# A change to a kernel

A Trainium2 kernel in raw Bass. Each change is traced through the code before it is run; then its result is given, and at the end why.

## The inputs

From the reference program:

~~~python
D_MODEL = 1024
BATCH = 1
SEQ = 1024
DEPTH = 1
DEC_BATCH = 8
DEC_SEQ = 8
PAST_LEN = 2048
PAGE_SIZE = 128
HEAD_DIM = 64
N_ATT_HEADS = 12
ATT_WIDTH = N_ATT_HEADS * HEAD_DIM
CONV_WIDTH = D_MODEL - ATT_WIDTH
MIX_WIDTH = ATT_WIDTH + CONV_WIDTH
CONV_K = 31
DILATED_BRANCHES = ((128, 1), (512, 4), (2048, 16))
MAX_WINDOW = 2048
N_BUCKETS = 32
MAX_EXACT = N_BUCKETS // 2
MAX_DISTANCE = 2048
N_MEM = 256
X_HEADS = 4
X_HEAD_DIM = D_MODEL // X_HEADS
D_FF = -(-(8 * D_MODEL) // (3 * 256)) * 256
EPS = 1e-6
ATT_SCALE = HEAD_DIM ** -0.5
X_SCALE = X_HEAD_DIM ** -0.5
kernel_name = 'hybrid_dilated_conformer_decoder_step'
_drawn_inputs = setup_inputs
def setup_inputs(seed: int = 0) -> dict:
    key = jax.random.key(seed)
    ks = jax.random.split(key, 32)
    f32 = jnp.float32
    buf_len = min(MAX_WINDOW, PAST_LEN)
    def nrm(k, shape, scale=1.0):
        return jax.random.normal(k, shape, f32) * scale
    def gain(k, shape):
        return 1.0 + 0.05 * jax.random.normal(k, shape, f32)
    return {
        'x_prompt': nrm(ks[0], (BATCH, SEQ, D_MODEL)),
        'x_sample': nrm(ks[1], (DEC_BATCH, DEC_SEQ, D_MODEL)),
        'mem_prompt': nrm(ks[2], (BATCH, N_MEM, D_MODEL)),
        'cache_win_k': nrm(ks[3], (DEPTH, DEC_BATCH, buf_len, N_ATT_HEADS, HEAD_DIM)),
        'cache_win_v': nrm(ks[4], (DEPTH, DEC_BATCH, buf_len, N_ATT_HEADS, HEAD_DIM)),
        'cache_conv': nrm(ks[5], (DEPTH, DEC_BATCH, CONV_K - 1, CONV_WIDTH), 0.5),
        'cache_mem_k': nrm(ks[6], (DEPTH, DEC_BATCH, N_MEM, X_HEADS, X_HEAD_DIM)),
        'cache_mem_v': nrm(ks[7], (DEPTH, DEC_BATCH, N_MEM, X_HEADS, X_HEAD_DIM)),
        'rpb_table': nrm(ks[8], (N_BUCKETS, N_ATT_HEADS), 0.5),
        'norm_mix_g': gain(ks[9], (DEPTH, D_MODEL)),
        'w_in': nrm(ks[10], (DEPTH, D_MODEL, 3 * ATT_WIDTH + 2 * CONV_WIDTH), D_MODEL ** -0.5),
        'conv_w': nrm(ks[11], (DEPTH, CONV_K, CONV_WIDTH), CONV_K ** -0.5),
        'conv_b': nrm(ks[12], (DEPTH, CONV_WIDTH), 0.02),
        'conv_ln_g': gain(ks[13], (DEPTH, CONV_WIDTH)),
        'conv_ln_b': nrm(ks[14], (DEPTH, CONV_WIDTH), 0.02),
        'w_out': nrm(ks[15], (DEPTH, MIX_WIDTH, D_MODEL), MIX_WIDTH ** -0.5),
        'norm_x_g': gain(ks[16], (DEPTH, D_MODEL)),
        'norm_mem_g': gain(ks[17], (DEPTH, D_MODEL)),
        'w_xq': nrm(ks[18], (DEPTH, D_MODEL, X_HEADS * X_HEAD_DIM), D_MODEL ** -0.5),
        'w_xk': nrm(ks[19], (DEPTH, D_MODEL, X_HEADS * X_HEAD_DIM), D_MODEL ** -0.5),
        'w_xv': nrm(ks[20], (DEPTH, D_MODEL, X_HEADS * X_HEAD_DIM), D_MODEL ** -0.5),
        'w_xo': nrm(ks[21], (DEPTH, X_HEADS * X_HEAD_DIM, D_MODEL), (X_HEADS * X_HEAD_DIM) ** -0.5),
        'norm_ffn_g': gain(ks[22], (DEPTH, D_MODEL)),
        'w_ffn_gate': nrm(ks[23], (DEPTH, D_MODEL, D_FF), D_MODEL ** -0.5),
        'w_ffn_up': nrm(ks[24], (DEPTH, D_MODEL, D_FF), D_MODEL ** -0.5),
        'w_ffn_down': nrm(ks[25], (DEPTH, D_FF, D_MODEL), D_FF ** -0.5),
        'norm_final_g': gain(ks[26], (D_MODEL,)),
    }
def setup_inputs(seed=0):
    import zlib
    import numpy as np
    out = dict(_drawn_inputs(seed))
    spreads = {}
    factors = {'conv_b': 4.631, 'conv_ln_g': 2.787, 'conv_ln_b': 8.0, 'norm_x_g': 8.0}
    for name, (base, spread) in spreads.items():
        noise = np.random.default_rng([zlib.crc32(name.encode()), seed]).standard_normal(out[name].shape)
        drawn = base * np.exp(spread * noise) if base else spread * noise
        out[name] = __import__('jax').numpy.asarray(drawn.astype(out[name].dtype))
    for name, factor in factors.items():
        out[name] = (out[name] * factor).astype(out[name].dtype)
    return out
~~~

## The kernel

This version passes the check below. Parts that the changes do not touch are left out, as marked.

~~~python
import math
from contextlib import ExitStack
import numpy as np
import concourse.bass as bass
from concourse import mybir
F32 = mybir.dt.float32
F32R = mybir.dt.float32r
ALU = mybir.AluOpType
ACT = mybir.ActivationFunctionType
AX = mybir.AxisListType
P = 128
D = 1024
KC = D // P
TP = 1024
NB, NI = 8, 8
TS = NB * NI
T = TP + TS
QT = TP // P
# ... lines 19 to 21 left out
HD, NH = 64, 12
AW = HD * NH
CW = D - AW
# ... lines 25 to 27 left out
NM = 256
XH, XD = 4, 256
FF = 2816
FC = FF // P
# ... lines 32 to 48 left out
    use = n // 2 + 1
# ... lines 50 to 65 left out
def layer_step(nc, A):
    ctx = ExitStack()
    with ctx:
        def sem(name):
            return ctx.enter_context(nc.semaphore(name))
        def sb(name, shape, dt=F32, where=ctx):
            return where.enter_context(nc.sbuf_tensor(name, shape, dt))
        bank = [ctx.enter_context(nc.psum_tensor(f"bank{i}", [P, 512], F32)) for i in range(8)]
# ... lines 74 to 77 left out
        ident = sb("ident", [P, P])
# ... lines 79 to 147 left out
        g_hi = sb("g_hi", [P, KC, T], F32R, s3)
        g_lo = sb("g_lo", [P, KC, T], F32R, s3)
# ... lines 150 to 153 left out
        def norm_tools(where, tag):
            return dict(sq=[sb(f"sq{i}{tag}", [P, T], where=where) for i in range(2)],
                        acc=sb(f"acc{tag}", [P, T], where=where),
                        tmp=[sb(f"tmp{i}{tag}", [P, T], where=where) for i in range(2)],
# ... lines 158 to 160 left out
        tools_x = norm_tools(s3a, "x")
        mn = sb("mn", [P, 2, D], where=s3a)
        m_hi = sb("m_hi", [P, KC, NM], F32R, s3a)
        m_lo = sb("m_lo", [P, KC, NM], F32R, s3a)
        m_kv = [[sb(f"m_kv{i}{e}", [P, NM], where=s3a) for i in range(2)] for e in range(2)]
# ... lines 166 to 171 stand in the diff
        s3c = ExitStack()
        qx = sb("qx", [P, KC, TP], where=s3c)
        xp = [sb(f"xp{i}", [P, NM], where=s3c) for i in range(2)]
        xp_T = [sb(f"xp_T{i}", [P, 2, 512], where=s3c) for i in range(2)]
        xmx = sb("xmx", [P, 2], where=s3c)
        xm = sb("xm", [P, 2], where=s3c)
        xrs = sb("xrs", [P, 2], where=s3c)
# ... lines 179 to 194 stand in the diff
        s4 = ExitStack()
        tools_f = norm_tools(s4, "f")
        act_hi = sb("act_hi", [P, 2, T], F32R, s4)
# ... lines 198 to 206 stand in the diff
        N_XO = N_XQ + KC
        N_FFN = N_XO + KC
# ... lines 209 to 219 left out
        x_loaded = [sem(f"x_loaded{i}") for i in range(2)]
# ... lines 221 to 226 left out
        tick = sem("tick")
# ... lines 228 to 255 left out
        stored = sem("stored")
# ... lines 257 to 277 left out
        xr_turned = sem("xr_turned")
# ... lines 279 to 286 left out
        n_diag = sem("n_diag")
        n_bc = sem("n_bc")
# ... lines 289 to 295 stand in the diff
        m_hi_done = sem("m_hi_done")
        m_lo_done = sem("m_lo_done")
# ... lines 298 to 304 left out
        xs_ready = sem("xs_ready")
# ... lines 306 to 308 left out
        xt_turned = sem("xt_turned")
        xt_done = sem("xt_done")
# ... lines 311 to 325 stand in the diff
        f_gated = sem("f_gated")
        f_hi = sem("f_hi")
        f_lo = sem("f_lo")
        d_ready = sem("d_ready")
        d_added = sem("d_added")
# ... lines 331 to 337 stand in the diff
            return (UNITS[s][1] + 1) * P
        def proj_products(slot, rhs_hi, rhs_lo, groups, banks, chunks=KC):
# ... lines 340 to 351 left out
        for which, last in ((0, 2), (1, 5)):
# ... lines 353 to 361 left out
        def _(sp_):
            def hold(s, value):
                sp_.wait_ge(s, value)
                sp_.sem_inc(tick, 1)
# ... lines 366 to 374 left out
            sp_.dma_start(x_nat[0][:, :], x_p[0:P, :]).then_inc(x_loaded[0], 16)
            sp_.dma_start(g_mix[:, :], A["norm_mix_g"].partition_broadcast(P)).then_inc(gmix_loaded, 16)
            sp_.dma_start(x_nat[1][:, :], x_p[P:2 * P, :]).then_inc(x_loaded[1], 16)
# ... lines 378 to 441 left out
            for b in range(NB):
                sp_.dma_start(A["out_sk"][b, BUF - NI:BUF, :], ks_nat[b * NI:(b + 1) * NI, :]).then_inc(stored, 16)
                sp_.dma_start(A["out_sv"][b, BUF - NI:BUF, :], vs_nat[b * NI:(b + 1) * NI, :]).then_inc(stored, 16)
# ... lines 445 to 448 left out
            def load_tiles(dst, src, row0, t0, t1, arrived):
                for t in range(t0, min(t1, FAR)):
                    part = src[bass.ds(row0 + 256 * t, 256), :].rearrange("(j r) c -> j r c", r=16)[:, 0:8, :]
                    sp_.dma_start(dst[:, t, :], part).then_inc(arrived, 16)
                near = max(t0, FAR)
                if t1 > near:
                    sp_.dma_start(dst[:, near:t1, :],
                                  src[bass.ds(row0 + NEAR0 + (near - FAR) * P, (t1 - near) * P), :]
                                  .rearrange("(t p) c -> p t c", p=P)).then_inc(arrived, 16)
# ... lines 458 to 478 left out
            for h in range(NH):
                sp_.dma_start(d_strip[h * NI:(h + 1) * NI, :],
                              bass.AP(tensor=A["g_scratch"].tensor, offset=h * GL + ZERO - 7,
                                      ap=[[1, NI], [1, BUF + NI]])).then_inc(strip_s, 16)
            load_batch(1, 1)
            with sp_.Fori(0, NB // 2 - 1) as i:
                for p in range(2):
                    load_batch(2 * i + (2 + p), p)
# ... lines 487 to 499 stand in the diff
                sp_.dma_start(w_raw[slot][:, :].rearrange("p (k c) -> p k c", c=P), src)\
                   .then_inc(w_loaded[slot], 16)
            with sp_.Fori(1, KC // 2) as i:
                for c in range(2):
                    load_w_at(N_OUT + c, i, 2, A["w_out"][:, bass.ds((2 * i + c) * P, P)]
# ... lines 505 to 510 left out
            with sp_.Fori(1, KC) as i:
                load_mem_w(i)
            with sp_.Fori(0, KC // 2) as i:
                for c in range(2):
                    load_w_at(N_XQ + c, i, 2, A["w_xq"][:, bass.ds((2 * i + c) * P, P)]
                              .rearrange("(k p) c -> p k c", p=P))
            sp_.wait_ge(m_kv_done, 2 * KC + 2)
# ... lines 518 to 539 stand in the diff
                              .rearrange("(k p) c -> p k c", p=P))
            def load_gate_up(n, i, row_i):
                for k, name in enumerate(("w_ffn_gate", "w_ffn_up") * 2):
                    if i is None:
                        load_w(n + k, w_cols(A[name], (k // 2) * P))
                    else:
                        load_w_at(n + k, i, 6, A[name][:, bass.ds((2 * i + (2 + k // 2)) * P, P)]
                                  .rearrange("(k p) c -> p k c", p=P))
                        copy_rows(i, k)
            def load_down(n, i):
                for k in range(2):
                    if i is None:
                        src = A["w_ffn_down"][(FC - 2) * P:FC * P, k * 512:(k + 1) * 512]
                        slot, use = weight_turn(n + k)
                        sp_.wait_ge(w_ready[slot], use - 1)
                    else:
                        src = A["w_ffn_down"][bass.ds(i * (2 * P), 2 * P), k * 512:(k + 1) * 512]
                        slot, use = weight_turn(n + k, i, 6)
                        hold(w_ready[slot], use - 1)
                    sp_.dma_start(w_raw[slot][:, :].rearrange("p (k c) -> p k c", c=512),
                                  src.rearrange("(k p) c -> p k c", p=P)).then_inc(w_loaded[slot], 16)
# ... lines 561 to 566 left out
            def copy_rows(i, k):
                if not copying[0]:
                    return
                src, dst = ((ck_rows, ok_rows), (cv_rows, ov_rows))[k // 3]
                row0 = i * BUF + (k % 3) * third
                sp_.dma_start(dst[bass.ds(row0, third), :], src[bass.ds(row0 + NI, third), :])\
                   .then_inc(stored, 16)
# ... lines 574 to 578 left out
            with sp_.Fori(NB, FFT - 1) as i:
                load_gate_up(N_FFN + 4, i, None)
                load_down(N_FFN + 8, i)
            load_down(N_FFN + 6 * FFT - 2, None)
            for t in range(QT + 1):
# ... lines 584 to 597 stand in the diff
            pool.memset(ones[:, :], 1.0).then_inc(pool_step, 1)
            pool.memset(eps[:, :], EPS).then_inc(pool_step, 1)
            pool.memset(vec_nat[:, :], 0.0).then_inc(pool_step, 1)
            pool.wait_ge(pool_step, 1)
            pool.affine_select(out=ident[:, :], in_=ident[:, :], compare_op=ALU.not_equal, fill=1.0, base=0,
                               pattern=[[-1, P]], channel_multiplier=1).then_inc(pool_step, 1)
            pool.memset(q_blk[:, :, :, :], 0.0).then_inc(pool_step, 1)
            def split(slot, use, first=False, behind=0):
                pool.wait_ge(w_loaded[slot], 16 * use)
                if not first:
                    pool.wait_ge(w_used[slot], use - 1)
                    pool.sem_inc(tick, 1)
                pool.tensor_copy(w_hi[slot][:, :], w_raw[slot][:, :]).then_inc(w_hi_done, 1)
                pool.wait_ge(w_hi_done, 2 * use + (slot - 1 - behind))
                pool.tensor_tensor(w_lo[slot][:, :], w_raw[slot][:, :], w_hi[slot][:, :].bitcast(F32),
                                   ALU.subtract).then_inc(w_ready[slot], 1)
# ... lines 614 to 618 left out
            with pool.Fori(N_MEM // 2 + 1, N_XQ // 2 + 1) as use:
                for slot in range(2):
                    pool.wait_ge(mw_hi, 2 * use + (slot - 1 - N_MEM))
                    pool.tensor_tensor(w_lo[slot][:, :], w_raw[slot][:, :], w_hi[slot][:, :].bitcast(F32),
                                       ALU.subtract).then_inc(w_ready[slot], 1)
# ... lines 624 to 627 left out
        def _(pe):
# ... lines 629 to 632 left out
            pe.transpose(bank[7][:, 128:152], gain_nat[:, :], ident[0:24, 0:24]).then_inc(vec_turned, 1)
# ... lines 634 to 639 left out
            for t in range(QT + 1):
                rows = P if t < QT else TS
# ... lines 642 to 701 left out
            def scores(pair, s):
                hh, qb = UNITS[s]
                half = slice(HD * hh, HD * hh + HD)
# ... lines 705 to 837 left out
            def back(b0, i=None, alone=False):
                p = b0 % 2
                pe.wait_ge(sx_done, b_at(b0, i, 1, 1))
                for j, (t0, t1) in enumerate(((0, 5), (5, 10), (10, 11))):
                    if j == 0 and b0 > 0:
                        pe.wait_ge(so_done, b_at(b0, i, 4, 0))
                    if j and not alone:
                        pe.wait_ge(sr_done, b_at(b0, i, 3, 3 + j))
                        if j == 2:
                            pe.sem_inc(tick, 1)
# ... lines 848 to 870 left out
            turn_out(NB - 2)
            back(NB - 1, alone=True)
            turn_out(NB - 1)
# ... lines 874 to 886 stand in the diff
                prods = [proj_products(s, *rhs, groups, banks[s]) for s in range(2)]
                ng = len(groups)
                with pe.Fori(0, turns) as i:
# ... lines 890 to 962 left out
            for v in range(XU + 3):
                if v < XU:
# ... lines 965 to 970 left out
                    last.then_inc(xs_ready, 1)
# ... lines 972 to 980 left out
                if v >= 3 and (v - 3) % 4 == 3:
# ... lines 982 to 985 left out
                    for c in range(2):
                        if hf >= 2:
                            pe.wait_ge(xv_lo, 2 * (hf - 2) + c + 1)
                        for m in range(2):
                            last = pe.matmul(bank[4 + 2 * (hf % 2) + c][:, :],
                                             mv_nat[:, m, h * XD + c * P:h * XD + (c + 1) * P],
# ... lines 992 to 1043 stand in the diff
            norm_factors(tools_f, 1)
            pe.wait_ge(n_lo, 3 * KC)
            ffn_prods = [[proj_products(s, g_hi, g_lo, GROUPS, bank[3 * s:3 * s + 3]) for s in range(2)]]
# ... lines 1047 to 1097 left out
        def _(act):
            act.wait_ge(pool_step, 5)
            for t in range(QT + 1):
                p, rows = t % 2, (P if t < QT else TS)
# ... lines 1102 to 1104 left out
                act.activation(x_sc[p][0:rows, :], x_nat[p][0:rows, :], ACT.Square,
                               accum_out=ssq[0:rows, p:p + 1]).then_inc(x_rms, 1)
                act.wait_ge(x_rms, 2 * t + 1)
                act.activation(rms[0:rows, p:p + 1], ssq[0:rows, p:p + 1], ACT.Sqrt, bias=eps[0:rows, 0:1],
                               scale=1.0 / D).then_inc(x_rms, 1)
                for tt in ([t - 1] if t else []) + ([t] if t == QT else []):
                    n = P if tt < QT else TS
                    for j in range(2):
                        act.wait_ge(x_turned, 2 * tt + j + 1)
                        src = bank[3 + 2 * (tt % 2) + j][:, :].rearrange("p (k n) -> p k n", k=4)[:, :, 0:n]
# ... lines 1115 to 1135 left out
            def attend(pair):
                for s in range(SLOTS):
# ... lines 1138 to 1147 left out
                    if s < 16:
# ... lines 1149 to 1152 left out
                        act.activation(sp[s % 2][:, 0:n], sp[s % 2][:, 0:n], ACT.Exp,
                                       bias=nmax[:, s % 2:s % 2 + 1],
                                       accum_out=rsum[:, s % 2:s % 2 + 1]).then_inc(ex_done, 1)
# ... lines 1156 to 1163 left out
            for g, (t0, n) in enumerate(GROUPS):
                act.wait_ge(ln_sums, 3 + g + 1)
                act.activation(ln_sd[:, t0:t0 + n], bank[3 + g][:, 0:n], ACT.Sqrt, bias=eps[:, 0:1],
                               scale=1.0 / CW).then_inc(ln_act, 1)
            for c in range(2):
                for g, (t0, n) in enumerate(GROUPS):
                    act.wait_ge(ln_step, 10 + 3 * c + g + 1)
                    act.activation(ln_sq[:, c, t0:t0 + n], y_conv[:, c, t0:t0 + n], ACT.Identity,
                                   bias=half_vec[:, c, 1:2], scale=half_vec[:, c, 0:1]).then_inc(ln_act, 1)
# ... lines 1173 to 1182 left out
            def softmax(b0, i=None):
                p = b0 % 2
                act.wait_ge(snm_done, s_at(b0, i, 2, 2))
                act.activation(srow[p][:, :], srow[p][:, :], ACT.Exp, bias=snm[:, p:p + 1],
                               accum_out=srs[:, p:p + 1]).then_inc(sx_done, 1)
# ... lines 1188 to 1224 left out
            for t in range(2):
                if t:
                    act.wait_ge(m_step, 2 * t)
                act.activation(tools_x["tmp"][0][:, 0:D], mn[:, t, :], ACT.Square,
                               accum_out=m_ssq[:, t:t + 1]).then_inc(m_step, 1)
# ... lines 1230 to 1239 left out
            def root(tools, turn):
                act.wait_ge(n_sum, turn + 1)
                for a, z, n in ((0, QT, P), (QT, QT + 1, TS)):
                    act.activation(tools["rms"][0:n, a:z], bank[7][0:n, a:z], ACT.Sqrt, bias=eps[0:n, 0:1],
                                   scale=1.0 / D).then_inc(n_rms, 1)
            def hi_part(tools, turn, k):
                    act.wait_ge(n_tmp, 3 * (KC * turn + k + 1))
                    act.activation(g_hi[:, k, :], tools["tmp"][k % 2][:, :], ACT.Copy).then_inc(n_hi, 1)
            squares(tools_x, 0)
            for t in range(2):
                for j in range(2):
                    act.wait_ge(m_turned, 2 * t + j + 1)
                    act.activation(m_hi[:, 4 * j:4 * j + 4, t * P:(t + 1) * P],
                                   (bank[0], bank[1], bank[2], bank[6])[2 * t + j][:, :]
                                   .rearrange("p (k n) -> p k n", k=4), ACT.Copy).then_inc(m_hi_done, 1)
            def mem_w_hi(n):
# ... lines 1256 to 1258 left out
                act.activation(w_hi[slot][:, :], w_raw[slot][:, :], ACT.Copy).then_inc(mw_hi, 1)
# ... lines 1260 to 1266 left out
            for c in range(KC):
                for kv in range(2):
# ... lines 1269 to 1272 left out
                    act.activation(m_kv[c % 2][kv][:, :], bank[kv][:, 0:NM], ACT.Copy).then_inc(m_read, 1)
# ... lines 1274 to 1279 left out
            for v in range(XH * QT + 4):
                if v < XH * QT:
# ... lines 1282 to 1285 left out
                    act.activation(xp[v % 2][:, :], bank[v % 2][:, 0:NM], ACT.Exp, bias=xmx[:, v % 2:v % 2 + 1],
                                   accum_out=xrs[:, v % 2:v % 2 + 1]).then_inc(xe_done, 1)
                if 2 <= v < XH * QT + 2:
# ... lines 1289 to 1293 left out
                    act.activation(xp_T[hf % 2][:, :, (u % 4) * P:(u % 4 + 1) * P],
                                   bank[2 + u % 2][:, 0:NM].rearrange("p (m n) -> p m n", m=2), ACT.Copy)\
                       .then_inc(xt_done, 1)
                if v >= 4 and (v - 4) % 4 == 3:
                    hf = (v - 4) // 4
                    for c in range(2):
                        act.wait_ge(xv_ready, 2 * hf + c + 1)
# ... lines 1301 to 1328 stand in the diff
                hi_part(tools_f, 1, k)
            def tanhs(n, i=None):
# ... lines 1331 to 1345 left out
            def act_hi_parts(i=None):
                if i is not None:
                    act.wait_ge(d_added, 24 * i + 26)
                for ch in range(2):
                    act.wait_ge(f_gated, 3 * ch + 3 if i is None else 6 * i + (6 + 3 * ch + 3))
                    act.activation(act_hi[:, ch, :], gated[:, ch, :], ACT.Copy).then_inc(f_hi, 1)
# ... lines 1352 to 1356 left out
            for k in range(KC):
# ... lines 1358 to 1360 left out
                act.activation(tools_f["sq"][k % 2][:, :], xT[:, k, :], ACT.Square).then_inc(r_squared, 1)
                act.wait_ge(r_squared, 2 * KC + k + 1)
                act.activation(xT[:, k, :], xT[:, k, :], ACT.Copy, scale=gains[:, 2 * KC + k:2 * KC + k + 1])\
                   .then_inc(y_scaled, 1)
            root(tools_f, 2)
# ... lines 1366 to 1376 stand in the diff
        def _(dve):
            def tab(ins):
# ... lines 1379 to 1415 left out
            def lo_part(t):
                n = P if t < QT else TS
                for j in range(2):
                    dve.wait_ge(hi_done, 2 * t + j + 1)
                    src = bank[3 + 2 * (t % 2) + j][:, :].rearrange("p (k n) -> p k n", k=4)[:, :, 0:n]
                    dve.tensor_tensor(h_lo[:, 4 * j:4 * j + 4, t * P:t * P + n], src,
                                      h_hi[:, 4 * j:4 * j + 4, t * P:t * P + n].bitcast(F32),
                                      ALU.subtract).then_inc(lo_done, 1)
            for t in range(QT + 1):
                p, rows = t % 2, (P if t < QT else TS)
                dve.wait_ge(x_rms, 2 * t + 2)
                dve.reciprocal(rinv[0:rows, p:p + 1], rms[0:rows, p:p + 1]).then_inc(x_rinv, 1)
# ... lines 1428 to 1455 left out
            def read_qkv(pair, m):
# ... lines 1457 to 1463 left out
                src = bank[g][:, 0:w]
# ... lines 1465 to 1473 left out
                else:
                    dve.tensor_scalar(q_T[pair.slot][:, t0:TP], src[:, 0:LAST_P], HD ** -0.5, None, ALU.mult)
                    for hh in range(2):
                        half = slice(HD * hh, HD * hh + HD)
# ... lines 1478 to 1481 left out
            def read_kv(pair, j):
# ... lines 1483 to 1489 left out
                dst, new = (v_nat[pair.slot], vs_nat) if j < 3 else (k_nat, ks_nat)
# ... lines 1491 to 1716 left out
                        dve.tensor_tensor(tools["acc"][:, :], tools["acc"][:, :], tools["sq"][s][:, :], ALU.add)\
# ... lines 1718 to 1735 left out
                    dve.scalar_tensor_tensor(out=x if turn == 2 else tools["tmp"][k % 2][:, t0:t0 + n], in0=x,
                                             scalar=gains[:, KC * turn + k:KC * turn + k + 1],
                                             in1=bank[3 + g][:, 0:n],
                                             op0=ALU.mult, op1=ALU.mult).then_inc(n_tmp, 1)
            def norm_lo(tools, turn, k):
                dve.wait_ge(n_hi, KC * (turn + 1) + k + 1)
                dve.tensor_tensor(g_lo[:, k, :], tools["tmp"][k % 2][:, :], g_hi[:, k, :].bitcast(F32),
                                  ALU.subtract).then_inc(n_lo, 1)
# ... lines 1744 to 1770 left out
            dve.sem_inc(m_kv_done, 2)
# ... lines 1772 to 1779 left out
            dve.sem_inc(xq_done, 6)
            with dve.Fori(0, KC // 2) as i:
                for s in range(2):
                    slot, use = weight_turn(N_XQ + s, i, 2)
                    for g, (t0, n) in enumerate(GROUPS):
# ... lines 1785 to 1791 left out
                        dve.tensor_scalar(qx[:, 2 * i + s, t0:t1], bank[3 * s + g][:, 0:t1 - t0], XD ** -0.5, None,
                                          ALU.mult).then_inc(xq_done, 1)
            for v in range(XH * QT + 5):
                if v < XH * QT:
                    dve.wait_ge(xs_ready, v + 1)
# ... lines 1797 to 1801 left out
                if 1 <= v < XH * QT + 1:
# ... lines 1803 to 1805 left out
                    dve.reciprocal(xrr[:, at], xrs[:, at]).then_inc(xn_done, 1)
                    dve.wait_ge(xn_done, 2 * u + 1)
                    dve.tensor_scalar(xp[u % 2][:, :], xp[u % 2][:, :], xrr[:, at], None, ALU.mult)\
                       .then_inc(xn_done, 1)
                if v >= 5 and (v - 5) % 4 == 3:
                    hf = (v - 5) // 4
                    for c in range(2):
                        dve.wait_ge(xv_hi, 2 * hf + c + 1)
# ... lines 1814 to 1849 stand in the diff
            for k in range(KC):
# ... lines 1851 to 1854 left out
            def gate(n, i=None):
                base = 0 if i is None else 4
                for ch in range(2):
                    for k in range(2):
                        slot, use = weight_turn(n + 2 * ch + k, i, 6)
                        for g, (t0, w) in enumerate(GROUPS):
# ... lines 1861 to 1870 left out
                            else:
# ... lines 1872 to 1877 left out
                                dve.scalar_tensor_tensor(out=out, in0=out, scalar=0.5, in1=bank[3 + g][:, 0:w],
                                                         op0=ALU.mult, op1=ALU.mult).then_inc(f_gated, 1)
# ... lines 1880 to 1887 left out
                dve.tensor_tensor(tools_f["acc"][:, :], tools_f["acc"][:, :], tools_f["sq"][k % 2][:, :], ALU.add)\
# ... lines 1889 to 1905 left out
            dve.sem_inc(d_added, 2)
# ... lines 1907 to 1912 left out
            dve.memset(tools_f["acc"][:, :], 0.0).then_inc(r_summed, 1)
            add_down(N_FFN + 6 * FFT - 2)
            sum_squares(KC - 1)
            inverse_roots(tools_f, 2)
# ... lines 1917 to 1925 stand in the diff
        'cache_mem_v', 'rpb_table', 'norm_mix_g', 'w_in', 'conv_w', 'conv_b', 'conv_ln_g', 'conv_ln_b', 'w_out',
        'norm_x_g', 'norm_mem_g', 'w_xq', 'w_xk', 'w_xv', 'w_xo', 'norm_ffn_g', 'w_ffn_gate', 'w_ffn_up',
        'w_ffn_down', 'norm_final_g']
_OUTS = [('out_yp', (1, TP, D)), ('out_ys', (NB, NI, D)), ('out_pk', (1, 1, TP, NH, HD)),
         ('out_pv', (1, 1, TP, NH, HD)), ('out_conv_p', (1, 1, HIST, CW)), ('out_mk', (1, 1, NM, XH, XD)),
         ('out_mv', (1, 1, NM, XH, XD)), ('out_sk', (1, NB, BUF, NH, HD)), ('out_sv', (1, NB, BUF, NH, HD)),
# ... lines 1932 to 1961 left out
        views[name] = nc.dram_tensor(f"{name}_dram", shape, _mybir.dt.from_np(_np.dtype('float32')),
                                     kind="ExternalOutput").ap()
# ... lines 1964 to 1970 left out
~~~

## The check

Each version is built for the chip and then run in the instruction-level simulator with its race detector on. The run must end, and the outputs must be finite and agree with the reference within bounds. A version can fail by a data race, a semaphore race, a deadlock, NaN or inf, wrong values, a read of memory that it has not written, or a refusal by the build. The simulator fills memory that was never written with NaN and refuses most reads of bytes that still belong to an earlier tile.

## Change 1, to the kernel above

~~~diff
--- before.py
+++ after.py
@@ -166,6 +166,8 @@
         mk_nat = tools_x["sq"][0][:, 0:2 * P].rearrange("p (t c) -> p t c", t=2)
         m_stat = sb("m_stat", [P, 6], where=s3a)
         m_ssq, m_rms, m_rinv = m_stat[:, 0:2], m_stat[:, 2:4], m_stat[:, 4:6]
+        xr_slot = [mn[:, 0, :], mn[:, 1, :]] + [tools_x["sq"][i][:, 0:D] for i in range(2)] \
+            + [tools_x["tmp"][0][:, 0:D], tools_x["acc"][:, 0:D]]
         s3a.close()
         s3b = ExitStack()
         qx_s = sb("qx_s", [P, KC, TS], where=s3b)
@@ -179,16 +181,13 @@
         xrr = sb("xrr", [P, 2], where=s3c)
         s3c.close()
         s3d = ExitStack()
-        ck = [sb(f"ck{i}", [P, 2, D], where=s3d) for i in range(2)]
-        cv = [sb(f"cv{i}", [P, 2, D], where=s3d) for i in range(2)]
-        ckt = sb("ckt", [P, 16, P], where=s3d)
-        cs_T = sb("cs_T", [P, 2, 256], where=s3d)
-        cs = sb("cs", [P, 2, NM], where=s3d)
-        cp_T = sb("cp_T", [P, 2, 256], where=s3d)
-        cmx = sb("cmx", [P, 2], where=s3d)
-        cm = sb("cm", [P, 2], where=s3d)
-        crs = sb("crs", [P, 2], where=s3d)
-        crr = sb("crr", [P, 2], where=s3d)
+        c_kv = [sb(f"c_kv{i}", [P, 2, D], where=s3d) for i in range(4)]
+        ckt = [sb(f"ckt{i}", [P, 512], where=s3d) for i in range(2)]
+        cq_pad = [sb(f"cq_pad{i}", [P, 320], where=s3d) for i in range(2)]
+        cs = [sb(f"cs{i}", [P, NM], where=s3d) for i in range(2)]
+        cp_T = [sb(f"cp_T{i}", [P, 2, P], where=s3d) for i in range(2)]
+        c_out = [sb(f"c_out{i}", [P, D], where=s3d) for i in range(2)]
+        c_stat = sb("c_stat", [P, 2, 4], where=s3d)
         s3d.close()
         s3b.close()
         s3m.close()
@@ -198,9 +197,11 @@
         act_lo = sb("act_lo", [P, 2, T], F32R, s4)
         gated = sb("gated", [P, 2, T], where=s4)
         f_th = sb("f_th", [P, T], where=s4)
-        y_nat = [sb(f"y_nat{i}", [P, D], where=s4) for i in range(2)]
         s4.close()
         s3.close()
+        s5 = ExitStack()
+        y_nat = [sb(f"y_nat{i}", [P, D], where=s5) for i in range(QT + 1)]
+        s5.close()
         N_OUT = FIRST_QKV + 3 * PAIRS
         N_MEM = N_OUT + KC
         N_XQ = N_MEM + 2 * KC
@@ -289,7 +290,6 @@
         n_tmp = sem("n_tmp")
         n_hi = sem("n_hi")
         n_lo = sem("n_lo")
-        c_step = sem("c_step")
         m_in = sem("m_in")
         m_step = sem("m_step")
         m_turned = sem("m_turned")
@@ -311,15 +311,23 @@
         xv_ready = sem("xv_ready")
         xv_hi = sem("xv_hi")
         xv_lo = sem("xv_lo")
-        ck_in = [sem(f"ck_in{i}") for i in range(2)]
-        cv_in = [sem(f"cv_in{i}") for i in range(2)]
-        ck_turned = [sem(f"ck_turned{i}") for i in range(2)]
-        ck_done = [sem(f"ck_done{i}") for i in range(2)]
+        c_in = [sem(f"c_in{i}") for i in range(4)]
+        cq_ready = sem("cq_ready")
+        ct_turned = [sem(f"ct_turned{i}") for i in range(2)]
+        ct_done = [sem(f"ct_done{i}") for i in range(2)]
         cs_ready = sem("cs_ready")
-        cs_done = sem("cs_done")
+        c_act = sem("c_act")
+        c_dve = sem("c_dve")
+        c_turned = sem("c_turned")
         co_ready = sem("co_ready")
+        co_done = [sem(f"co_done{i}") for i in range(2)]
+        co_turned = sem("co_turned")
         co_hi = sem("co_hi")
         co_lo = sem("co_lo")
+        c_zero = sem("c_zero")
+        def own_head(h):
+            return bank[h // 2][:, 256 * (h % 2):256 * (h % 2) + 256]\
+                .rearrange("p (c b r) -> p c b r", c=2, b=4)[:, :, :, NI * h:NI * h + NI]
         f_ready = sem("f_ready")
         f_tanh = sem("f_tanh")
         f_gate = sem("f_gate")
@@ -331,7 +339,6 @@
         y_scaled = sem("y_scaled")
         y_turned = sem("y_turned")
         y_done = [sem(f"y_done{i}") for i in range(2)]
-        y_out = [sem(f"y_out{i}") for i in range(2)]
         UNITS = [(hh, qb) for hh in range(2) for qb in range(QT)]
         SLOTS = len(UNITS) + 1
         def unit_keys(s):
@@ -487,13 +494,13 @@
             sp_.wait_ge(so_done, 4 * NB)
             sp_.dma_start(tools_x["tmp"][1][:, 0:D], A["norm_mem_g"].partition_broadcast(P)).then_inc(m_in, 16)
             for t in range(QT + 1):
-                if t >= 2:
-                    sp_.wait_ge(xr_turned, 2 * (t - 1))
+                if t >= 6:
+                    sp_.wait_ge(xr_turned, 2 * (t - 5))
                 rows, src = (P, x_p[t * P:(t + 1) * P, :]) if t < QT else (TS, x_s)
-                sp_.dma_start(mn[0:rows, t % 2, :], src).then_inc(x_loaded[t % 2], 16)
+                sp_.dma_start(xr_slot[t % 6][0:rows, :], src).then_inc(x_loaded[t // 3 % 2], 16)
             for t in range(2):
-                sp_.wait_ge(xr_turned, 2 * (QT + t))
-                sp_.dma_start(mn[:, 1 - t, :], A["mem_prompt"][(1 - t) * P:(2 - t) * P, :]).then_inc(m_in, 16)
+                sp_.wait_ge(xr_turned, 2 * (t + 7))
+                sp_.dma_start(mn[:, t, :], A["mem_prompt"][t * P:(t + 1) * P, :]).then_inc(m_in, 16)
             def load_w_at(n, i, per, src):
                 slot, use = weight_turn(n, i, per)
                 hold(w_ready[slot], use - 1)
@@ -518,22 +525,16 @@
             sp_.dma_start(A["out_mv"].rearrange("(t p) c -> p t c", p=P), mv_nat[:, :, :]).then_inc(stored, 16)
             for c in range(2):
                 load_w(N_XO + c, w_cols(A["w_xo"], c * P))
-            sp_.wait_ge(xv_lo, 16)
-            def load_mem(dst, name, b, arrived):
-                sp_.dma_start(dst[:, :, :], A[name].rearrange("b t c -> (b t) c")[bass.ds(b * NM, NM), :]
-                              .rearrange("(t p) c -> p t c", p=P)).then_inc(arrived, 16)
-            for b in range(2):
-                load_mem(ck[b], "cache_mem_k", b, ck_in[b])
-            for b in range(2):
-                load_mem(cv[b], "cache_mem_v", b, cv_in[b])
-            with sp_.Fori(0, NB // 2 - 1) as i:
-                for p in range(2):
-                    hold(cs_ready, 2 * i + (p + 1))
-                    load_mem(ck[p], "cache_mem_k", 2 * i + (2 + p), ck_in[p])
-            with sp_.Fori(0, NB // 2 - 1) as i:
-                for p in range(2):
-                    hold(co_ready, 2 * i + (p + 1))
-                    load_mem(cv[p], "cache_mem_v", 2 * i + (2 + p), cv_in[p])
+            for n in range(2 * NB):
+                name, b = (("cache_mem_k", n) if n < NB else ("cache_mem_v", n - NB))
+                if n < 4:
+                    sp_.wait_ge(xs_ready, QT * (n + 1))
+                elif n < NB + 4:
+                    sp_.wait_ge(ct_turned[1], 2 * (n - 3))
+                else:
+                    sp_.wait_ge(co_ready, 2 * (n - NB - 3))
+                sp_.dma_start(c_kv[n % 4][:, :, :], A[name][b, :, :].rearrange("(t p) c -> p t c", p=P))\
+                   .then_inc(c_in[n % 4], 16)
             with sp_.Fori(1, KC // 2) as i:
                 for c in range(2):
                     load_w_at(N_XO + c, i, 2, A["w_xo"][:, bass.ds((2 * i + c) * P, P)]
@@ -584,14 +585,12 @@
                 sp_.wait_ge(y_done[0], t + 1)
                 sp_.wait_ge(y_done[1], t + 1)
                 rows, dst = (P, A["out_yp"][t * P:(t + 1) * P, :]) if t < QT else (TS, A["out_ys"])
-                sp_.dma_start(dst, y_nat[t % 2][0:rows, :]).then_inc(y_out[t % 2], 16)
-            sp_.wait_ge(y_out[0], 16 * 5)
-            sp_.wait_ge(y_out[1], 16 * 4)
+                sp_.dma_start(dst, y_nat[t][0:rows, :]).then_inc(stored, 16)
             sp_.wait_ge(mk_out, 16 * KC)
             sp_.wait_ge(v_out[0], 48)
             sp_.wait_ge(v_out[1], 48)
             sp_.wait_ge(k_out, 96)
-            sp_.wait_ge(stored, 16 * (3 + 2 * NB + 1 + 6 * NB))
+            sp_.wait_ge(stored, 16 * (3 + 2 * NB + 1 + 6 * NB + QT + 1))
         @block.gpsimd
         def _(pool):
             pool.memset(ident[:, :], 0.0).then_inc(pool_step, 1)
@@ -874,13 +873,14 @@
             pe.wait_ge(so_done, 4 * NB)
             for t in range(QT + 1):
                 rows = P if t < QT else TS
-                pe.wait_ge(x_loaded[t % 2], 16 * (5 - t % 2 + t // 2 + 1))
+                if t % 3 == 0:
+                    pe.wait_ge(x_loaded[t // 3 % 2], (16 * 8, 16 * 7, 16 * 11)[t // 3])
                 for j in range(2):
                     if t >= 2:
                         pe.wait_ge(xr_done[j], t - 1)
                     for k in range(4):
                         last = pe.transpose(bank[3 + 2 * (t % 2) + j][:, k * P:k * P + rows],
-                                            mn[0:rows, t % 2, (4 * j + k) * P:(4 * j + k + 1) * P],
+                                            xr_slot[t % 6][0:rows, (4 * j + k) * P:(4 * j + k + 1) * P],
                                             ident[0:rows, 0:rows])
                     last.then_inc(xr_turned, 1)
             def project_stream(n0, turns, step, rhs, banks, groups, free, ready, free_per, base=0):
@@ -992,52 +992,58 @@
                                              xp_T[hf % 2][:, m, :], start=m == 0, stop=m == 1)
                         last.then_inc(xv_ready, 1)
             pe.wait_ge(xv_lo, 16)
-            with pe.Fori(0, NB // 2) as i:
-                for p in range(2):
-                    b = 2 * i + p
-                    pe.wait_ge(ck_in[p], 16 * i + 16)
-                    for j in range(4):
-                        pe.wait_ge(ck_done[j % 2], 4 * i + (2 * p + j // 2 + 1))
-                        for k in range(4):
-                            t, cc = divmod(4 * j + k, KC)
-                            last = pe.transpose(bank[j][:, k * P:(k + 1) * P], ck[p][:, t, cc * P:(cc + 1) * P],
-                                                ident[:, :])
-                        last.then_inc(ck_turned[j % 2], 1)
-                    for e in range(2):
-                        pe.wait_ge(ck_done[e], 4 * i + (2 * p + 4))
-                    pe.wait_ge(cs_done, 2 * i + (p + 1))
-                    for t in range(2):
-                        for h in range(XH):
-                            for c in range(2):
-                                last = pe.matmul(bank[4 + p][:, 32 * t + 8 * h:32 * t + 8 * h + 8],
-                                                 ckt[:, 8 * t + 2 * h + c, :],
-                                                 qx_s[:, 2 * h + c, bass.ts(b, NI)], start=c == 0, stop=c == 1)
-                    last.then_inc(cs_ready, 1)
-            pe.wait_ge(cs_done, NB + 2)
-            for rg in range(2):
-                for t in range(2):
-                    last = pe.transpose(bank[6][:, rg * NM + t * P:rg * NM + (t + 1) * P],
-                                        cs_T[:, t, rg * P:(rg + 1) * P], ident[:, :])
-            last.then_inc(c_step, 1)
-            pe.wait_ge(c_step, 8)
-            for rg in range(2):
-                for t in range(2):
-                    last = pe.transpose(bank[7][:, t * NM + rg * P:t * NM + (rg + 1) * P],
-                                        cs[:, rg, t * P:(t + 1) * P], ident[:, :])
-            last.then_inc(c_step, 1)
-            pe.wait_ge(c_step, 10)
-            with pe.Fori(0, NB // 2) as i:
-                for p in range(2):
-                    b = 2 * i + p
-                    pe.wait_ge(cv_in[p], 16 * i + 16)
-                    pe.wait_ge(co_lo, 2 * i + (p + 1))
-                    for cc in range(KC):
-                        for t in range(2):
-                            last = pe.matmul(bank[p][:, 8 * cc:8 * cc + 8], cv[p][:, t, cc * P:(cc + 1) * P],
-                                             cp_T[:, t, bass.ds(32 * b + 8 * (cc // 2), NI)],
-                                             start=t == 0, stop=t == 1)
-                    last.then_inc(co_ready, 1)
-            pe.wait_ge(co_lo, NB + 2)
+            for q in range(XH * NB + 1):
+                if q < XH * NB:
+                    b, h = divmod(q, XH)
+                    if h == 0:
+                        pe.wait_ge(c_in[b % 4], 16 * (b // 4 + 1))
+                    if q >= 2:
+                        pe.wait_ge(ct_done[q % 2], q // 2)
+                    for c in range(2):
+                        for m in range(2):
+                            last = pe.transpose(bank[q % 2][:, (2 * c + m) * P:(2 * c + m + 1) * P],
+                                                c_kv[b % 4][:, m, (2 * h + c) * P:(2 * h + c + 1) * P], ident[:, :])
+                    last.then_inc(ct_turned[q % 2], 1)
+                if q >= 1:
+                    b, h = divmod(q - 1, XH)
+                    if h == 0:
+                        pe.wait_ge(cq_ready, b + 1)
+                    pe.wait_ge(ct_done[(q - 1) % 2], (q - 1) // 2 + 1)
+                    for c in range(2):
+                        last = pe.matmul(bank[4 + b // 4][32 * (b % 4):32 * (b % 4) + 32, 0:NM],
+                                         cq_pad[b % 2][:, 32 * (2 * h + c):32 * (2 * h + c) + 32],
+                                         ckt[(q - 1) % 2][:, c * NM:(c + 1) * NM], start=h == 0 and c == 0,
+                                         stop=h == XH - 1 and c == 1)
+                    if h == XH - 1:
+                        last.then_inc(cs_ready, 1)
+            for e in range(2):
+                pe.wait_ge(c_act, 2 * e + 1)
+                for m in range(2):
+                    last = pe.transpose(bank[2 + e][:, m * P:(m + 1) * P], cs[e][:, m * P:(m + 1) * P], ident[:, :])
+                last.then_inc(c_turned, 1)
+                pe.wait_ge(c_act, 2 * e + 2)
+                for b4 in range(4):
+                    b = 4 * e + b4
+                    pe.wait_ge(c_in[b % 4], 16 * (b // 4 + 3))
+                    for half in range(2):
+                        if e and b4 == 0:
+                            pe.wait_ge(co_done[half], 1)
+                        for m in range(2):
+                            last = pe.matmul(bank[6 + half][32 * b4:32 * b4 + 32, :],
+                                             cp_T[e][:, m, 32 * b4:32 * b4 + 32],
+                                             c_kv[b % 4][:, m, 512 * half:512 * half + 512],
+                                             start=m == 0, stop=m == 1)
+                        last.then_inc(co_ready, 1)
+            for e in range(2):
+                for half in range(2):
+                    pe.wait_ge(co_done[half], e + 1)
+                    if e:
+                        pe.wait_ge(co_lo, 2 * half + 2)
+                    for k in range(4):
+                        last = pe.transpose(bank[half][:, k * P:(k + 1) * P],
+                                            c_out[e][:, (4 * half + k) * P:(4 * half + k + 1) * P], ident[:, :])
+                    last.then_inc(co_turned, 1)
+            pe.wait_ge(co_lo, 8)
             project_stream(N_XO, KC // 2, None, (g_hi, g_lo), residual_banks, GROUPS,
                            r_added, r_ready, 6, 30)
             norm_sums(tools_f, 1)
@@ -1301,28 +1307,38 @@
                         act.activation(g_hi[:, 2 * (hf // 2) + c, 512 * (hf % 2):512 * (hf % 2) + 512],
                                        bank[4 + 2 * (hf % 2) + c][:, :], ACT.Copy).then_inc(xv_hi, 1)
             act.wait_ge(xv_lo, 16)
-            act.sem_inc(ck_done[0], 2)
-            with act.Fori(0, NB // 2) as i:
-                for p in range(2):
-                    for j in (0, 2):
-                        act.wait_ge(ck_turned[0], 4 * i + (2 * p + j // 2 + 1))
-                        act.activation(ckt[:, 4 * j:4 * j + 4, :], bank[j][:, :].rearrange("p (k n) -> p k n", k=4),
-                                       ACT.Copy).then_inc(ck_done[0], 1)
-            act.wait_ge(c_step, 3)
-            for rg in range(2):
-                act.activation(cs[:, rg, :], bank[6][:, rg * NM:(rg + 1) * NM], ACT.Exp, bias=cmx[:, rg:rg + 1],
-                               accum_out=crs[:, rg:rg + 1]).then_inc(c_step, 1)
-            act.wait_ge(c_step, 9)
-            act.activation(cp_T[:, :, :], bank[7][:, :].rearrange("p (t n) -> p t n", t=2), ACT.Copy)\
-               .then_inc(c_step, 1)
-            with act.Fori(0, NB // 2) as i:
-                for p in range(2):
-                    b = 2 * i + p
-                    act.wait_ge(co_ready, 2 * i + (p + 1))
-                    act.sem_inc(tick, 1)
-                    act.activation(g_hi[:, :, bass.ds(TP + b * NI, NI)],
-                                   bank[p][:, 0:TS].rearrange("p (k i) -> p k i", k=KC), ACT.Copy)\
-                       .then_inc(co_hi, 1)
+            def keys_of(b):
+                for h in (0, 2):
+                    act.wait_ge(ct_turned[0], 2 * b + h // 2 + 1)
+                    act.activation(ckt[0][:, :], bank[0][:, :], ACT.Copy).then_inc(ct_done[0], 1)
+            def exp_of(e):
+                act.wait_ge(c_dve, 2 * e + 2)
+                act.activation(cs[e][:, :], bank[4 + e][:, 0:NM], ACT.Exp, bias=c_stat[:, e, 1:2],
+                               accum_out=c_stat[:, e, 2:3]).then_inc(c_act, 1)
+            def turned_of(e):
+                act.wait_ge(c_turned, e + 1)
+                act.activation(cp_T[e][:, :, :], bank[2 + e][:, 0:NM].rearrange("p (m n) -> p m n", m=2), ACT.Copy)\
+                   .then_inc(c_act, 1)
+            for b in range(4):
+                keys_of(b)
+            keys_of(4)
+            exp_of(0)
+            for b in range(5, NB):
+                keys_of(b)
+            turned_of(0)
+            exp_of(1)
+            for e in range(2):
+                act.wait_ge(c_dve, 5 + e)
+                act.wait_ge(co_ready, 8 * e + 7)
+                act.activation(c_out[e][:, 0:512], bank[6][:, :], ACT.Copy, scale=c_stat[:, e, 3:4])\
+                   .then_inc(co_done[0], 1)
+                if e == 0:
+                    turned_of(1)
+            for e in range(2):
+                for h in range(XH):
+                    act.wait_ge(co_turned, 2 * e + h // 2 + 1)
+                    act.activation(g_hi[:, 2 * h:2 * h + 2, TP + 32 * e:TP + 32 * e + 32]
+                                   .rearrange("p c (b i) -> p c b i", b=4), own_head(h), ACT.Copy).then_inc(co_hi, 1)
             squares(tools_f, 1)
             root(tools_f, 1)
             for k in range(KC):
@@ -1366,11 +1382,9 @@
             for t in range(QT + 1):
                 n = P if t < QT else TS
                 act.wait_ge(y_turned, 2 * t + 1)
-                if t >= 2:
-                    act.wait_ge(y_out[t % 2], 16 * (t // 2))
                 if t == 0:
                     act.wait_ge(n_rinv, 6)
-                act.activation(y_nat[t % 2][0:n, 0:512], (bank[0], bank[2])[t % 2][0:n, :], ACT.Copy,
+                act.activation(y_nat[t][0:n, 0:512], (bank[0], bank[2])[t % 2][0:n, :], ACT.Copy,
                                scale=tools_f["rinv"][0:n, t:t + 1])\
                    .then_inc(y_done[0], 1)
         @block.vector
@@ -1814,36 +1828,46 @@
                         at = (slice(None), 2 * (hf // 2) + c, slice(512 * (hf % 2), 512 * (hf % 2) + 512))
                         dve.tensor_tensor(g_lo[at], bank[4 + 2 * (hf % 2) + c][:, :], g_hi[at].bitcast(F32),
                                           ALU.subtract).then_inc(xv_lo, 1)
-            dve.sem_inc(ck_done[1], 2)
-            dve.sem_inc(cs_done, 2)
-            with dve.Fori(0, NB // 2) as i:
-                for p in range(2):
-                    b = 2 * i + p
-                    for j in (1, 3):
-                        dve.wait_ge(ck_turned[1], 4 * i + (2 * p + j // 2 + 1))
-                        dve.tensor_copy(ckt[:, 4 * j:4 * j + 4, :], bank[j][:, :].rearrange("p (k n) -> p k n", k=4))\
-                           .then_inc(ck_done[1], 1)
-                    dve.wait_ge(cs_ready, 2 * i + (p + 1))
-                    dve.tensor_copy(cs_T[:, :, bass.ts(b, 32)], bank[4 + p][:, 0:64].rearrange("p (t r) -> p t r", t=2))\
-                       .then_inc(cs_done, 1)
-            dve.wait_ge(c_step, 1)
-            dve.tensor_reduce(cm[:, :], bank[6][:, :].rearrange("p (r m) -> p r m", r=2), AX.X, ALU.max)\
-               .then_inc(c_step, 1)
-            dve.wait_ge(c_step, 2)
-            dve.tensor_scalar(cmx[:, :], cm[:, :], -1.0, None, ALU.mult).then_inc(c_step, 1)
-            dve.wait_ge(c_step, 5)
-            dve.reciprocal(crr[:, :], crs[:, :]).then_inc(c_step, 1)
-            dve.wait_ge(c_step, 6)
-            for rg in range(2):
-                dve.tensor_scalar(cs[:, rg, :], cs[:, rg, :], crr[:, rg:rg + 1], None, ALU.mult).then_inc(c_step, 1)
-            dve.sem_inc(co_lo, 2)
-            with dve.Fori(0, NB // 2) as i:
-                for p in range(2):
-                    b = 2 * i + p
-                    dve.wait_ge(co_hi, 2 * i + (p + 1))
-                    at = (slice(None), slice(None), bass.ds(TP + b * NI, NI))
-                    dve.tensor_tensor(g_lo[at], bank[p][:, 0:TS].rearrange("p (k i) -> p k i", k=KC),
-                                      g_hi[at].bitcast(F32), ALU.subtract).then_inc(co_lo, 1)
+            def pad_queries(b):
+                if b >= 2:
+                    dve.wait_ge(cs_ready, b - 1)
+                for c in range(2):
+                    last = dve.tensor_copy(cq_pad[b % 2][:, 32 * c:32 * c + 288].rearrange("p (h r) -> p h r", h=XH)
+                                           [:, :, 0:NI],
+                                           qx_s[:, :, b * NI:(b + 1) * NI].rearrange("p (h c) i -> p h c i", c=2)
+                                           [:, :, c, :])
+                last.then_inc(cq_ready, 1)
+            for p in range(2):
+                last = dve.memset(cq_pad[p][:, :], 0.0)
+            last.then_inc(c_zero, 1)
+            dve.wait_ge(c_zero, 1)
+            pad_queries(0)
+            for b in range(NB):
+                if b < NB - 1:
+                    pad_queries(b + 1)
+                for h in (1, 3):
+                    dve.wait_ge(ct_turned[1], 2 * b + h // 2 + 1)
+                    dve.tensor_copy(ckt[1][:, :], bank[1][:, :]).then_inc(ct_done[1], 1)
+                if b % 4 == 3:
+                    e = b // 4
+                    dve.wait_ge(cs_ready, b + 1)
+                    dve.tensor_reduce(c_stat[:, e, 0:1], bank[4 + e][:, 0:NM], AX.X, ALU.max).then_inc(c_dve, 1)
+                    dve.wait_ge(c_dve, 2 * e + 1)
+                    dve.tensor_scalar(c_stat[:, e, 1:2], c_stat[:, e, 0:1], -1.0, None, ALU.mult).then_inc(c_dve, 1)
+            for e in range(2):
+                dve.wait_ge(c_act, 2 * e + 1)
+                dve.reciprocal(c_stat[:, e, 3:4], c_stat[:, e, 2:3]).then_inc(c_dve, 1)
+                dve.wait_ge(c_dve, 5 + e)
+                dve.wait_ge(co_ready, 8 * e + 8)
+                dve.tensor_scalar(c_out[e][:, 512:D], bank[7][:, :], c_stat[:, e, 3:4], None, ALU.mult)\
+                   .then_inc(co_done[1], 1)
+            for e in range(2):
+                for h in range(XH):
+                    dve.wait_ge(co_hi, 4 * e + h + 1)
+                    at = (slice(None), slice(2 * h, 2 * h + 2), slice(TP + 32 * e, TP + 32 * e + 32))
+                    dve.tensor_tensor(g_lo[at].rearrange("p c (b i) -> p c b i", b=4), own_head(h),
+                                      g_hi[at].rearrange("p c (b i) -> p c b i", b=4).bitcast(F32), ALU.subtract)\
+                       .then_inc(co_lo, 1)
             add_residual(N_XO, tools_f, 1)
             inverse_roots(tools_f, 1)
             diagonals(tools_f, 1)
@@ -1917,9 +1941,7 @@
             for t in range(QT + 1):
                 n = P if t < QT else TS
                 dve.wait_ge(y_turned, 2 * t + 2)
-                if t >= 2:
-                    dve.wait_ge(y_out[t % 2], 16 * (t // 2))
-                dve.tensor_scalar(y_nat[t % 2][0:n, 512:D], (bank[1], bank[6])[t % 2][0:n, :],
+                dve.tensor_scalar(y_nat[t][0:n, 512:D], (bank[1], bank[6])[t % 2][0:n, :],
                                   tools_f["rinv"][0:n, t:t + 1], None, ALU.mult)\
                    .then_inc(y_done[1], 1)
 _INS = ['x_prompt', 'x_sample', 'mem_prompt', 'cache_win_k', 'cache_win_v', 'cache_conv', 'cache_mem_k',
~~~

### Trace

1. Hunks in order.
 - `xr_slot`: six x tiles over `mn`, `sq`, `tmp[0]`, `acc`.
 - s3d: `c_kv` x4, `ckt` x2, `cq_pad` x2, `cs`, `cp_T`, `c_out`, `c_stat` replace the old set.
 - `y_nat`: nine tiles in a new s5, after s3 closes.
 - Semaphores: `c_step`, `ck_*`, `cv_in`, `cs_done`, `y_out` go; `c_in`, `cq_ready`, `ct_*`, `c_act`, `c_dve`, `c_turned`, `co_done`, `co_turned`, `c_zero` come; `own_head` is added.
 - SP: x reload, mem_prompt order, cache loads, y stores on `stored`.
 - PE: x transposes, cache attention on banks 0-7.
 - ACT and DVE: matching evacuation, and the y writes without `y_out`.

2. x reload counts. The first pass left `x_loaded` at 80 and 64 (five and four tiles). Tiles 0-2 bring sem 0 to 128, tiles 3-5 bring sem 1 to 112, tiles 6-8 bring sem 0 to 176, matching `(16 * 8, 16 * 7, 16 * 11)`. Could a tile 6 increment satisfy the 128 wait early? Its load waits `xr_turned` 2, which comes after PE passed 128. Tile 8 reuses slot 2 after `xr_turned` 6, meaning tiles 0-2 are turned.

3. mem_prompt: `mn[:, 0]` last held tile 6 and its load waits 14; `mn[:, 1]` held tile 7 and waits 16. Both agree. The consumers' `m_in` wait is left out, as are the first writes of `sq` and `acc` by the norm; they cannot be judged here.

4. Do the c_kv DMAs overwrite live `qx`? s3c and s3d start at the same offset; `qx` is 8 x 4096 B and `c_kv[n]` is 8192 B, so buffer n covers chunks 2n and 2n+1, which are head n. The load waits `xs_ready` at `QT * (n + 1)`, when that head's eight score groups are complete. The four end exactly with `qx` at 32768 B. Behind them `ckt` covers `xp` and part of `xp_T[0]`; `cq_pad` and `cs` cover the rest of `xp_T`. Their first writers come after `xv_hi` 16 (DVE) or after transposes that follow `xv_lo` 16. The old tenants are finished.

5. Cache slot reuse. n=4 waits `ct_turned[1]` 2 (batch 0 turned); n=8 waits 10 (batch 4, same slot); n=11 waits 16. n=12 waits `co_ready` 2, both halves of batch 0. PE expects `c_in` 16, 32 for keys and 48, 64 for values; the loads give these in that order.

6. Key pipeline, q=0,1,2. Transpose q=2 waits `ct_done[0]` 1. Matmul q-1=1 waits `ct_done[1]` 1. Can ACT overwrite `ckt[0]` for q=2 before matmul 0 has read it? Matmul 0 is issued in trip 1 and transpose 2 in trip 2. The Trainium skill states that MATMULs complete in program order, so `ct_turned[0]` reaching 2 covers it. Last trip: q=32 only runs matmul 31, waiting `ct_done[1]` 16, and DVE gives 16.

7. Padding. The copy places head h at 32c+72h; the stationary block starts at 64h+32c, so the query lands at 8h within its 32 columns. The end is 32+288=320, the buffer width. `memset` zeros the rest, with `c_zero` waited. `pad_queries(b)` waits `cs_ready` b-1, the last read of that parity. The `qx_s` read comes after older DVE work that `c_zero` also covers.

8. Score accumulation. `start=h == 0 and c == 0` clears bank 4 or 5 over one quadrant, since the output is 32 rows at 0/32/64/96. By the skill the zero region is bank x quadrant, so four batches in one bank are independent; foreign rows add zeros. These column positions are legal there too.

9. Deadlock hunt. DVE at b=3 waits `cs_ready` 4: trip q=16 needs load n=4, `ct_done[0]` 8 and `ct_done[1]` 8, all already supplied. ACT runs `keys_of(4)` before `exp_of(0)`: q=18 needs matmul 16 to have passed `cq_ready` 5, and `pad_queries(4)` precedes the reduce. No cycle.
 `c_act` goes exp 1, turned 2, exp 3, turned 4; PE waits 1, 2, 3, 4. `c_dve` goes 1 to 6; ACT waits 2, 4, 5, 6. `turned_of(1)` follows `c_out[0]`'s first half, which needs only `co_ready` 7, and PE reaches that without ACT. PE for e=1 waits `co_done` 1 on each half.

10. Values. `c_stat[:, e, 3:4]` is a per-row reciprocal, and output rows 32*b4+8h+i are the same rows as the scores. `own_head(h)` reads bank h//2, chunks 2(h%2)+c, which are chunks 2h+c of `c_out`; columns 32b+8h+i go to token TP+32e+8b+i. PE waits `co_lo` 2 and 4 before e=1 reuses banks 0 and 1, and 8 at the end. The patterns have three free dims, and the subtract takes one PSUM input.

11. Bank conflicts. ACT takes bank 6 and DVE bank 7, on separate waits. In the last loop, after `co_hi` 1, DVE reads head 0 from bank 0 while ACT may go straight on to head 1, also in bank 0. Nothing orders these reads. On the chip the skill counts two engines reading one bank and quadrant together as `PSUM_COLLISION`. The bytes are disjoint and neither access writes. Printed older loops put the next ACT read in another bank, so they do not show how the simulator treats a read pair. This remains open.

12. y tiles. 9 x 4096 = 36864 B starts where s3 starts; `g_hi` and `g_lo` alone are 69632 B, so the tiles fit inside the space of s3. Their PE readers precede `y_turned`, on which ACT and DVE wait. Each tile is written once, so dropping `y_out` loses nothing; `stored` gains QT + 1 = 9 increments and the final wait counts them.

13. Space. s3d is 32768+4096+2560+2048+2048+8192+32 = 51744 B, a few KiB above the old set, while s4 loses 8192 B. The total cannot be formed from the printed lines.

14. Counts, aliases and values all close. The riskiest new access is the c_kv DMA over `qx`, closed by `sp_.wait_ge(xs_ready, QT * (n + 1))`. The main doubt is the pair of reads of bank 0 (and likewise bank 1) in step 11, which would show as a bank conflict if read pairs are checked. A pass is the likelier forecast.

Verdict before the run: it passes the check (chance of passing: 62 in 100).

### Result

The version failed with a data race.

~~~text
PsumBankConflict: PSUM bank conflict (core 0): DVE READ(bank0) and the earlier Activation READ(bank0) both use PSUM bank 0, partitions 0-31, and nothing orders them: the earlier instruction is Activation instruction #606 and engine DVE is only synchronized with Activation instructions through #605.
Prior Instruction I-8738 : ACT Activation wait:S[co_turned]>=1 out=[dt.float32r@g_hi_set+3200:[[8704, 128], [1088, 2], [1, 32]]] in=[dt.float32@bank0_set+264:[[512, 128], [32, 8], [1, 8]], 0, 1, 0] func=ActivationFunctionType.Copy  update:S[co_hi]++1
Current Instruction I-12055 : DVE TensorTensor wait:S[co_hi]>=1 out=[dt.float32r@g_lo_set+1024:[[8704, 128], [1088, 2], [1, 32]]] in=[dt.float32@bank0_set:[[512, 128], [32, 8], [1, 8]], dt.float32@g_hi_set+1024:[[8704, 128], [1088, 2], [1, 32]]] op=AluOpType.subtract  update:S[co_lo]++1
~~~

## Trying a fix

Step 11 already found this fault. Activation #606 reads `bank0_set+264`, head 1, while the DVE subtract of head 0 waits only `co_hi` 1, hence #605. DVE must wait for both ACT reads of a bank; this leaves ACT's own waits unchanged and covers bank 1 too.

~~~diff
--- before.py
+++ after.py
@@ -1864,5 +1864,5 @@
             for e in range(2):
                 for h in range(XH):
-                    dve.wait_ge(co_hi, 4 * e + h + 1)
+                    dve.wait_ge(co_hi, 4 * e + 2 * (h // 2) + 2)
                     at = (slice(None), slice(2 * h, 2 * h + 2), slice(TP + 32 * e, TP + 32 * e + 32))
                     dve.tensor_tensor(g_lo[at].rearrange("p c (b i) -> p c b i", b=4), own_head(h),
~~~

DVE now waits for 2, 2, 4, 4 and then 6, 6, 8, 8, so both ACT reads of a bank precede its reads. ACT returns to bank 0 or 1 only after PE's `co_lo` 2 or 4, so the next round is ordered as well. ACT needs nothing from DVE within one bank, so no cycle forms. The remaining risk is a later fault, in the residual stage or the `y_nat` tiles, which the stopped run never reached. Chance of passing: 87 in 100.

The patched version passed the check.

The run confirms that with the new wait the check ends clean, residual stage and `y_nat` stores included. It does not show how a chip behaves, since the patched version was not run on one. The patch cures the fault: both ACT reads of a bank now precede DVE's. Given up is the overlap of head 0's subtract with head 1's copy, and likewise for heads 2 and 3. The printed code shows no second place to mend.

## Why change 1 failed

The rule is in the message and in the Trainium skill's PSUM page: two engines may not use one bank and quadrant at once, reads of disjoint columns included. In the removed loops each ACT copy took the other `bank[p]`, and PE's `co_lo` wait gated the return. By the skill page an overlap raises `PSUM_COLLISION` and mostly gives readers wrong data; that was not run here.

The trace in hindsight. Step 11 found the right pair and the right rule, then left them undecided: "The bytes are disjoint and neither access writes", "This remains open". Neither point excuses the pair, because the skill page lists ScalarE reads with VectorE reads and disjoint columns as colliding. Step 14 then forecast a pass although it named this pair as the main doubt.

Step 11 is right that the older loops do not show how the simulator treats a read pair. They do show the structure that avoids one. The change placed two heads in one bank and still waited for one copy at a time.

Step 4 has a small slip: `cq_pad` and `cs` end at 8704 B behind `qx`, so `cp_T` covers the last 1536 B of `xp_T`.

Step 9 says that the first half of `c_out[0]` needs only `co_ready` 7. ACT also waits `c_dve` 5 there, which DVE gives after `exp_of(0)`, and PE's value products before it wait `c_act` 2, which ACT has given by then. The finding of no cycle stands.

To carry over. When a change packs several units into one PSUM bank that two engines use, check that each access of one engine is ordered, either way round, against every access of the other to the same bank and quadrant, not merely against the access to the unit it needs; disjoint columns and two reads do not exempt the pair.
